# Rescheduling the key-normalisation stages in the gates phase and splitting the last token block's stores

A Trainium2 kernel in raw Bass, reviewed for correctness before it was run.

## The reference

~~~python
import math
import jax, jax.numpy as jnp
from jax import lax
import numpy as np
D_MODEL = 1024
BATCH = 1
SEQ = 2048
DEPTH = 1
HEAD_DIM = 64
MIX_WIDTH = D_MODEL
RWKV_WIDTH = MIX_WIDTH // 2
ATTN_WIDTH = MIX_WIDTH - RWKV_WIDTH
RWKV_HEADS = RWKV_WIDTH // HEAD_DIM
ATTN_Q_HEADS = ATTN_WIDTH // HEAD_DIM
ATTN_KV_HEADS = 2
ATTN_GROUP = ATTN_Q_HEADS // ATTN_KV_HEADS
DECAY_LORA = 64
ICLR_LORA = 64
GATE_LORA = 128
N_DIRS = 2
WINDOW = 128
BLOCK = 128
REL_BUCKETS = 32
REL_MAX_DIST = 128
D_FF = ((8 * D_MODEL // 3 + 127) // 128) * 128
CONV_WIDTH = 3
NORM_EPS = 1e-6
LNX_EPS = 64e-5
RWKV_SPLITS = [RWKV_WIDTH, 2 * RWKV_WIDTH, 3 * RWKV_WIDTH,
               3 * RWKV_WIDTH + DECAY_LORA, 3 * RWKV_WIDTH + DECAY_LORA + ICLR_LORA]
RWKV_COLS = 3 * RWKV_WIDTH + DECAY_LORA + ICLR_LORA + GATE_LORA
KV_COLS = ATTN_KV_HEADS * HEAD_DIM
ATTN_COLS = ATTN_WIDTH + 2 * KV_COLS
N_IN = RWKV_COLS + ATTN_COLS
kernel_name = "hybrid_rwkv7_swa_convglu_encoder"
def rms_norm(x, g, eps=NORM_EPS):
    xf = x.astype(jnp.float32)
    y = xf * lax.rsqrt(jnp.mean(xf * xf, axis=-1, keepdims=True) + eps)
    return (y * g.astype(jnp.float32)).astype(x.dtype)
def t5_bucket(rel):
    nb = REL_BUCKETS // 2
    max_exact = nb // 2
    ret = jnp.where(rel > 0, nb, 0)
    n = jnp.abs(rel)
    large = max_exact + (jnp.log(jnp.maximum(n, 1).astype(jnp.float32) / max_exact)
                         / math.log(REL_MAX_DIST / max_exact) * (nb - max_exact)).astype(jnp.int32)
    large = jnp.minimum(large, nb - 1)
    return ret + jnp.where(n < max_exact, n, large)
def rwkv7_step(S, inp):
    r, w, k, v, a, b = inp
    sa = jnp.einsum('dbhvk,dbhk->dbhv', S, a)
    S = S * w[..., None, :] + sa[..., None] * b[..., None, :] + v[..., :, None] * k[..., None, :]
    y = jnp.einsum('dbhvk,dbhk->dbhv', S, r)
    return S, y
def rwkv7_bidir(p, mu_prev, mu_next, w0, w2, a0, a2, g2, k_k, k_a, r_k, lnx_w, lnx_b):
    B, T, _ = p.shape
    H, N, C = RWKV_HEADS, HEAD_DIM, RWKV_WIDTH
    pf = p.astype(jnp.float32)
    prev = jnp.pad(pf, ((0, 0), (1, 0), (0, 0)))[:, :-1]
    nxt = jnp.pad(pf, ((0, 0), (0, 1), (0, 0)))[:, 1:]
    pf = pf + mu_prev * (prev - pf) + mu_next * (nxt - pf)
    r, k, v, xw, xa, xg = jnp.split(pf, RWKV_SPLITS, axis=-1)
    w_raw = w0[:, None, None, :] + jnp.einsum('btr,drc->dbtc', jnp.tanh(xw), w2)
    decay = jnp.exp(-jnp.exp(-jax.nn.softplus(-w_raw) - 0.5))
    iclr = jax.nn.sigmoid(a0[:, None, None, :] + jnp.einsum('btr,drc->dbtc', xa, a2))
    gate = jax.nn.sigmoid(xg) @ g2
    heads = lambda t: t.reshape(t.shape[:-1] + (H, N))
    kk = heads(k * k_k)
    kk = kk * lax.rsqrt(jnp.sum(kk * kk, axis=-1, keepdims=True) + 1e-12)
    kd = k[None] * (1.0 + (iclr - 1.0) * k_a)
    b = heads(iclr) * kk[None]
    def dirs(t):
        t = jnp.stack([t[0], jnp.flip(t[1], axis=1)])
        return jnp.moveaxis(t, 2, 0)
    shared = lambda t: jnp.broadcast_to(t[None], (N_DIRS,) + t.shape)
    xs = (dirs(shared(heads(r))), dirs(heads(decay)), dirs(heads(kd)),
          dirs(shared(heads(v))), dirs(shared(-kk)), dirs(b))
    S0 = jnp.zeros((N_DIRS, B, H, N, N), jnp.float32)
    _, y = lax.scan(rwkv7_step, S0, xs)
    y = jnp.moveaxis(y, 0, 2)
    y = y[0] + jnp.flip(y[1], axis=1)
    mu = jnp.mean(y, axis=-1, keepdims=True)
    var = jnp.mean(jnp.square(y - mu), axis=-1, keepdims=True)
    y = ((y - mu) * lax.rsqrt(var + LNX_EPS)).reshape(B, T, C) * lnx_w + lnx_b
    bonus = jnp.sum(heads(r) * heads(kd[0] + kd[1]) * r_k, axis=-1, keepdims=True) * heads(v)
    return ((y + bonus.reshape(B, T, C)) * gate).astype(p.dtype)
def banded_attention(q, k, v, q_gain, k_gain, rel_bias, sink):
    B, T, _ = q.shape
    nb = T // BLOCK
    q = rms_norm(q.reshape(B, T, ATTN_Q_HEADS, HEAD_DIM), q_gain)
    k = rms_norm(k.reshape(B, T, ATTN_KV_HEADS, HEAD_DIM), k_gain)
    v = v.reshape(B, T, ATTN_KV_HEADS, HEAD_DIM)
    qb = q.reshape(B, nb, BLOCK, ATTN_KV_HEADS, ATTN_GROUP, HEAD_DIM)
    def windows(t):
        tp = jnp.pad(t, ((0, 0), (BLOCK, BLOCK), (0, 0), (0, 0)))
        tp = tp.reshape(B, nb + 2, BLOCK, ATTN_KV_HEADS, HEAD_DIM)
        return jnp.concatenate([tp[:, :-2], tp[:, 1:-1], tp[:, 2:]], axis=2)
    kw, vw = windows(k), windows(v)
    s = jnp.einsum('bnqhgd,bnkhd->bnhgqk', qb, kw).astype(jnp.float32) * (HEAD_DIM ** -0.5)
    q_off = jnp.arange(BLOCK)[:, None]
    k_off = jnp.arange(3 * BLOCK)[None, :] - BLOCK
    rel = k_off - q_off
    bias = rel_bias[t5_bucket(rel)].astype(jnp.float32)
    bias = jnp.transpose(bias, (2, 0, 1)).reshape(ATTN_KV_HEADS, ATTN_GROUP, BLOCK, 3 * BLOCK)
    k_pos = jnp.arange(nb)[:, None] * BLOCK + k_off
    valid = (jnp.abs(rel) <= WINDOW)[None] & ((k_pos >= 0) & (k_pos < T))[:, None, :]
    s = jnp.where(valid[None, :, None, None], s + bias, -jnp.inf)
    sink_l = sink.astype(jnp.float32).reshape(ATTN_KV_HEADS, ATTN_GROUP)[None, None, :, :, None, None]
    m = jnp.maximum(jnp.max(s, axis=-1, keepdims=True), sink_l)
    pr = jnp.exp(s - m)
    denom = jnp.sum(pr, axis=-1, keepdims=True) + jnp.exp(sink_l - m)
    o = jnp.einsum('bnhgqk,bnkhd->bnqhgd', (pr / denom).astype(v.dtype), vw)
    return o.reshape(B, T, ATTN_WIDTH)
def conv_glu(h, w_up, conv_w, conv_b, w_down):
    T = h.shape[1]
    u = h @ w_up
    pad = CONV_WIDTH // 2
    up = jnp.pad(u, ((0, 0), (pad, pad), (0, 0)))
    u = sum(up[:, i:i + T] * conv_w[i] for i in range(CONV_WIDTH)) + conv_b
    g, val = jnp.split(u, 2, axis=-1)
    return (jax.nn.silu(g) * val) @ w_down
def setup_inputs(seed: int = 0) -> dict:
    key = jax.random.key(seed)
    ks = jax.random.split(key, 26)
    L, C = DEPTH, RWKV_WIDTH
    nrm = lambda k, shape, s: jax.random.normal(k, shape, jnp.float32) * s
    return {
        "x": nrm(ks[0], (BATCH, SEQ, D_MODEL), 1.0),
        "g_mix": 1.0 + nrm(ks[1], (L, D_MODEL), 0.02),
        "w_in": nrm(ks[2], (L, D_MODEL, N_IN), D_MODEL ** -0.5),
        "mu_prev": jax.random.uniform(ks[3], (L, RWKV_COLS), jnp.float32, 0.0, 0.5),
        "mu_next": jax.random.uniform(ks[4], (L, RWKV_COLS), jnp.float32, 0.0, 0.5),
        "w0": jax.random.uniform(ks[5], (L, N_DIRS, C), jnp.float32, -6.5, -1.0),
        "w2": nrm(ks[6], (L, N_DIRS, DECAY_LORA, C), 0.1),
        "a0": nrm(ks[7], (L, N_DIRS, C), 0.3),
        "a2": nrm(ks[8], (L, N_DIRS, ICLR_LORA, C), 0.5 * ICLR_LORA ** -0.5),
        "g2": nrm(ks[9], (L, GATE_LORA, C), GATE_LORA ** -0.5),
        "k_k": 0.85 + nrm(ks[10], (L, C), 0.05),
        "k_a": 1.0 + nrm(ks[11], (L, C), 0.05),
        "r_k": nrm(ks[12], (L, RWKV_HEADS, HEAD_DIM), 0.1),
        "lnx_w": 1.0 + nrm(ks[13], (L, C), 0.02),
        "lnx_b": nrm(ks[14], (L, C), 0.01),
        "q_gain": 1.0 + nrm(ks[15], (L, HEAD_DIM), 0.02),
        "k_gain": 1.0 + nrm(ks[16], (L, HEAD_DIM), 0.02),
        "rel_bias": nrm(ks[17], (REL_BUCKETS, ATTN_Q_HEADS), 0.3),
        "sink": nrm(ks[18], (L, ATTN_Q_HEADS), 0.5),
        "w_out": nrm(ks[19], (L, MIX_WIDTH, D_MODEL), MIX_WIDTH ** -0.5),
        "g_ffn": 1.0 + nrm(ks[20], (L, D_MODEL), 0.02),
        "w_up": nrm(ks[21], (L, D_MODEL, 2 * D_FF), D_MODEL ** -0.5),
        "conv_w": nrm(ks[22], (L, CONV_WIDTH, 2 * D_FF), CONV_WIDTH ** -0.5),
        "conv_b": nrm(ks[23], (L, 2 * D_FF), 0.01),
        "w_down": nrm(ks[24], (L, D_FF, D_MODEL), D_FF ** -0.5),
    }
def reference(x, g_mix, w_in, mu_prev, mu_next, w0, w2, a0, a2, g2, k_k, k_a, r_k, lnx_w, lnx_b,
              q_gain, k_gain, rel_bias, sink, w_out, g_ffn, w_up, conv_w, conv_b, w_down):
    for l in range(DEPTH):
        h = rms_norm(x, g_mix[l])
        proj = h @ w_in[l]
        p_rwkv = proj[..., :RWKV_COLS]
        q = proj[..., RWKV_COLS:RWKV_COLS + ATTN_WIDTH]
        k = proj[..., RWKV_COLS + ATTN_WIDTH:RWKV_COLS + ATTN_WIDTH + KV_COLS]
        v = proj[..., RWKV_COLS + ATTN_WIDTH + KV_COLS:]
        y_rwkv = rwkv7_bidir(p_rwkv, mu_prev[l], mu_next[l], w0[l], w2[l], a0[l], a2[l], g2[l],
                             k_k[l], k_a[l], r_k[l], lnx_w[l], lnx_b[l])
        y_attn = banded_attention(q, k, v, q_gain[l], k_gain[l], rel_bias, sink[l])
        x = x + jnp.concatenate([y_rwkv, y_attn], axis=-1) @ w_out[l]
        x = x + conv_glu(rms_norm(x, g_ffn[l]), w_up[l], conv_w[l], conv_b[l], w_down[l])
    return x
_drawn_inputs = setup_inputs
def setup_inputs(seed=0):
    import zlib
    import numpy as np
    out = dict(_drawn_inputs(seed))
    spreads = {}
    factors = {'g_mix': 3.504,
     'w2': 4.276,
     'lnx_w': 28.062,
     'lnx_b': 60.821,
     'q_gain': 8.0,
     'k_gain': 8.0,
     'rel_bias': 7.87,
     'sink': 8.0,
     'g_ffn': 12.647,
     'conv_b': 24.917}
    for name, (base, spread) in spreads.items():
        noise = np.random.default_rng([zlib.crc32(name.encode()), seed]).standard_normal(out[name].shape)
        drawn = base * np.exp(spread * noise) if base else spread * noise
        out[name] = __import__('jax').numpy.asarray(drawn.astype(out[name].dtype))
    for name, factor in factors.items():
        out[name] = (out[name] * factor).astype(out[name].dtype)
    return out
~~~

## The kernel before

This version passed the check below.

Parts that the change does not touch are left out, as marked.

~~~python
from contextlib import ExitStack
import numpy as np
import concourse.bass as bass
from concourse import mybir
ALU = mybir.AluOpType
ACT = mybir.ActivationFunctionType
AX_X = mybir.AxisListType.X
F32 = mybir.dt.float32
F32R = mybir.dt.float32r
P = 128
T = 2048
DM = 1024
KD = DM // P
NT = 512
TN = T // NT
HD = 64
RW = 512
RU = RW // P
R_TILES = 14
AH = 8
L = 64
NCH = T // L
NB = T // P
FT = 22
EPS = 1e-6
LNX_EPS = 64e-5
KAPPA = float(np.exp(-0.5))
NEG = -1e30
CONST_COLS = dict(ident=128, heads_ones=128, all_ones=128)
MASK_COLS = dict(halves=2, both0=128, both1=128, running0=128, running1=128)
# ... lines 31 to 58 left out
def semaphores(nc, ctx, phase, names):
    return {n: ctx.enter_context(nc.semaphore(f"{phase}_{n}")) for n in names}
# ... lines 61 to 67 left out
STEP = 16
BIAS_COPIES = STEP + P // STEP - 1
def first_block(nc, K):
    QK = AH // 2 + 1
    MT = QK + 1
    ITEMS = TN * MT
    SCALE = {3: range(0, 2), 4: range(2, 5), 5: range(5, 8)}
    HIGH = {4: range(0, 4), 5: range(4, 8)}
    with ExitStack() as ctx:
        sb = lambda n, s, t=F32: ctx.enter_context(nc.sbuf_tensor("first_" + n, s, t))
        ps = lambda n, s: ctx.enter_context(nc.psum_tensor("first_" + n, s, F32))
        S = semaphores(nc, ctx, "first", [
# ... lines 80 to 109 left out
        def slots(eng, body):
            for g in range(ITEMS):
                body(g, g // MT, g % MT)
        with nc.Block() as block:
            @block.sync
            def _(sp):
# ... lines 116 to 133 left out
                def body(g, n, m):
                    if g + 2 < ITEMS:
                        load_w(g + 2)
                    if m == 0 and n + 1 < TN:
# ... lines 138 to 147 left out
            def _(pe):
# ... lines 149 to 190 left out
                slots(pe, body)
                turn_v(ITEMS - 1)
            @block.scalar
            def _(act):
# ... lines 195 to 245 left out
                def body(g, n, m):
                    if g + 1 < ITEMS:
                        split(g + 1)
                    if g >= 1:
# ... lines 250 to 258 left out
                slots(act, body)
                copy_v(ITEMS - 1)
            @block.gpsimd
            def _(pool):
# ... lines 263 to 273 left out
                def body(g, n, m):
                    if g + 1 < ITEMS:
                        split(g + 1)
                    if n + 1 < TN and m >= 3:
# ... lines 278 to 322 left out
def attention_block(nc, K):
    HH = AH // 2
    W = 3 * P
    ITEMS = NB * AH
    PB = 2 * HH
    GROUPS = ITEMS // HH
    SCALE, TURN, WEIGH = 5, 7, 9
    with ExitStack() as ctx:
        sb = lambda n, s: ctx.enter_context(nc.sbuf_tensor("attention_" + n, s, F32))
        ps = lambda n, s: ctx.enter_context(nc.psum_tensor("attention_" + n, s, F32))
        S = semaphores(nc, ctx, "attention", [
# ... lines 334 to 347 left out
        ident = K.const("ident")
        items = [(i, i // AH, i % AH) for i in range(ITEMS)]
        def window(b):
            return (P if b == 0 else 0, 2 * P if b == NB - 1 else W)
# ... lines 352 to 362 left out
        def slots(eng, *stages):
            last = max(lag for lag, _ in stages)
            for i in range(ITEMS + last):
                for lag, stage in stages:
                    if 0 <= i - lag < ITEMS:
                        stage(*items[i - lag])
        with nc.Block() as block:
            @block.sync
            def _(sp):
                rows = K.bias_rows
                def load(b):
                    done(sp, "scored", (b - 1) * AH)
                    for j in range(2):
# ... lines 376 to 378 left out
                sp.wait_ge(S["q_zeroed"], 1)
                load(0)
                load(1)
                for a in range(P // STEP):
                    src = bass.AP(rows.tensor, P - 1 + a * (512 - STEP),
                                  [[511, STEP], [BIAS_COPIES * 512, AH], [1, W]])
                    sp.dma_start(bias[a * STEP:(a + 1) * STEP], src).then_inc(S["bias_in"], 16)
                for b in range(NB):
                    if b + 2 < NB:
                        load(b + 2)
                    for j in range(2):
                        sp.wait_ge(S["out_copied"], 2 * b + j + 1)
# ... lines 391 to 503 left out
def rwkv_project_block(nc, K):
    RKV = 3 * RU
    with ExitStack() as ctx:
        sb = lambda n, s, t=F32: ctx.enter_context(nc.sbuf_tensor("rwkv_project_" + n, s, t))
        S = semaphores(nc, ctx, "rwkv_project", ["padded", "keep_a", "keep_set", "w_in", "w_hi", "w_lo"]
# ... lines 509 to 517 left out
        p_proj = ctx.enter_context(nc.psum_tensor("p_rwkv", [P, 2, TN, NT], F32))
# ... lines 519 to 521 left out
        with nc.Block() as block:
            @block.sync
            def _(sp):
                def load(m):
                    sp.dma_start(w[:, :, :].rearrange("p k c -> p (k c)"),
                                 w_dram[:, bass.ds(m, 1), :]).then_inc(S["w_in"], 16)
                load(0)
                sp.wait_ge(S["w_lo"], 1)
                load(1)
                sp.wait_ge(S["lora_in"], 16)
                for d in range(2):
# ... lines 533 to 537 left out
                with sp.Fori(1, RKV // 2 + 1) as i:
                    for b in range(2):
                        sp.wait_ge(S["w_lo"], i * 2 + b)
                        load(i * 2 + b)
                        sp.wait_ge(S[f"mixed2{b}"], i)
                        sp.dma_start(store[:, bass.ds(i * 2 - 2 + b, 1)].rearrange("p m c t -> p (m c) t"),
# ... lines 544 to 577 left out
                def tile(g, b, first, last):
                    if b == 0:
                        if not first:
                            act.wait_ge(S["projected1"], g * TN)
                        split(g * 2 + 1, 1)
                    elif not last:
                        act.wait_ge(S["projected0"], g * TN + TN)
                        split(g * 2 + 2, 0)
                    for n in range(TN):
                        act.wait_ge(S[f"projected{b}"], g * TN + n + 1)
                        if n == 0 and not first:
                            act.wait_ge(S[f"mixed2{b}"], g)
                        nc.scalar.copy(raw[:, b, 1 + n * NT:1 + (n + 1) * NT],
                                       p_proj[:, b, n]).then_inc(S[f"copied{b}"], 1)
                        if last and b == 1 and n == 1:
                            act.wait_ge(S["mixed20"], R_TILES // 2)
                            nc.scalar.activation(K.xw[0:64, :], mix[0:64, 0], ACT.Tanh).then_inc(S["lora_copied"], 1)
                            nc.scalar.copy(K.xw[64:128, :], mix[64:128, 0]).then_inc(S["lora_copied"], 1)
                pairs(act, tile)
            @block.vector
            def _(dve):
                def split(m, b):
                    dve.wait_ge(S["w_hi"], m + 1)
                    nc.vector.tensor_tensor(w_lo[:, b], w[:, :, :], w_hi[:, b].bitcast(F32),
                                            ALU.subtract).then_inc(S["w_lo"], 1)
                split(0, 0)
                for b in range(2):
                    nc.vector.memset(raw[:, b, 0:T + 2:T + 1], 0.0).then_inc(S["padded"], 1)
                nc.vector.tensor_scalar(keep[:, :], mu_p, -1.0, 1.0, ALU.mult, ALU.add).then_inc(S["keep_a"], 1)
                dve.wait_ge(S["keep_a"], 1)
                nc.vector.tensor_tensor(keep[:, :], keep[:, :], mu_n, ALU.subtract).then_inc(S["keep_set"], 1)
                dve.wait_ge(S["keep_set"], 1)
                def tile(g, b, first, last):
                    m = bass.ds(g * 2 + b, 1)
                    if not (last and b):
                        split(g * 2 + b + 1, 1 - b)
                    if last and b:
                        mixed(g, b, m, K.xg, slice(0, T - NT - 1), TN - 1, 1)
                        mixed(g, b, m, K.xg, slice(T - NT - 1, T), TN, 2)
                    else:
                        mixed(g, b, m, mix[:, b], slice(0, T), TN, 1, not first)
                def mixed(g, b, m, to, at, quarters, nth, reused=False):
                    here, left, right = (slice(at.start + j, at.stop + j) for j in (1, 0, 2))
                    dve.wait_ge(S[f"copied{b}"], g * TN + quarters)
                    if reused:
                        dve.wait_ge(S[f"stored{b}"], g * 16)
                    nc.vector.tensor_scalar(to[:, at], raw[:, b, here], keep[:, m], None,
                                            ALU.mult).then_inc(S[f"mixed0{b}"], 1)
                    dve.wait_ge(S[f"mixed0{b}"], g + nth)
                    nc.vector.scalar_tensor_tensor(out=to[:, at], in0=raw[:, b, left], scalar=mu_p[:, m],
                                                   in1=to[:, at], op0=ALU.mult, op1=ALU.add).then_inc(
                        S[f"mixed1{b}"], 1)
                    dve.wait_ge(S[f"mixed1{b}"], g + nth)
                    nc.vector.scalar_tensor_tensor(out=to[:, at], in0=raw[:, b, right], scalar=mu_n[:, m],
                                                   in1=to[:, at], op0=ALU.mult, op1=ALU.add).then_inc(
                        S[f"mixed2{b}"], 1)
                pairs(dve, tile)
        end_phase(nc, S)
GATES = ("csum0", "b1_0", "kd_0", "kk", "csum1", "b1_1", "kd_1")
GATE = {n: slice(RU * j, RU * j + RU) for j, n in enumerate(GATES)}
def gates_block(nc, K):
    CN = NT // L
    TT = NT // P
    ITEMS = 2 * RU
    RAW_AT = {0: 1, ITEMS + 3: 2, 2 * ITEMS + 3: 3}
    ROOTS_AT = {4: 0, ITEMS + 2: 1, 2 * ITEMS - 1: 2, 3 * ITEMS - 1: 3}
    SUMS_AT = {5: 0, ITEMS + 2: 1, 2 * ITEMS - 1: 2, 3 * ITEMS - 1: 3}
    UNIT_AT = {6: 0, ITEMS + 2: 1, 2 * ITEMS - 1: 2, 3 * ITEMS - 1: 3}
    IRING = 9
    with ExitStack() as ctx:
        sb = lambda n, s: ctx.enter_context(nc.sbuf_tensor("gates_" + n, s, F32))
        ps = lambda n, s: ctx.enter_context(nc.psum_tensor("gates_" + n, s, F32))
        S = semaphores(nc, ctx, "gates", [
            "tok_lora", "iclr_lora", "ss", "csum", "sig", "iclr", "sq", "log", "inv", "row", "kk", "b1",
            "ones", "less", "csum_out", "keep", "kd", "kn", "w_in", "k_in0", "k_in1", "saved0", "saved1"])
        lora = K.lora
        tri = sb("tri", [P, 2, P])
        row = sb("row", [P, T])
        keys = sb("keys", [P, 2, CN, RU, L])
        out = sb("out", [P, 2, CN, len(GATES) * RU, L])
        kk = sb("kk", [P, RU, NT])
        inv = sb("inv", [P, RU, NT])
        iclr = sb("iclr", [P, IRING, NT])
        keep = sb("keep", [P, 2, NT])
        sig = sb("sig", [P, 2, RW])
        less = sb("less", [P, RU])
        p_tok = ps("p_tok", [P, 2, RW])
        p_iclr = ps("p_iclr", [P, 2, NT])
        p_csum = ps("p_csum", [P, 2, RU, P])
        p_ss = ps("p_ss", [P, 2, NT])
        by_chunk = lambda ap: ap.rearrange("p (c t) -> p c t", t=L)
        group = lambda name: GATE[name].start
        items = [(n, i, i // RU, i % RU) for n in range(TN) for i in range(ITEMS)]
        def done(eng, name, n):
            if n > 0:
                eng.wait_ge(S[name], n)
        def out_free(eng, n):
            if n >= 2:
                eng.wait_ge(S[f"saved{n % 2}"], 16 * len(GATES) if n % 2 == 0 else 32)
        with nc.Block() as block:
            @block.sync
            def _(sp):
                src = K.rkv.rearrange("c p m t -> p c (m t)")
                dst = K.gates.rearrange("c p m t -> p c (m t)")
                def load(n):
                    sp.dma_start(keys[:, n % 2].rearrange("p c m t -> p c (m t)"),
                                 src[:, n * CN:(n + 1) * CN, RU * L:2 * RU * L]).then_inc(
                        S[f"k_in{n % 2}"], 16)
                load(0)
                load(1)
                for n in range(TN):
                    def save(first, last):
                        at = slice(group(first) * L, (group(last) + RU) * L)
                        sp.dma_start(dst[:, n * CN:(n + 1) * CN, at],
                                     out[:, n % 2, :, group(first):group(last) + RU].rearrange(
                                         "p c m t -> p c (m t)")).then_inc(S[f"saved{n % 2}"], 16)
                    if n == 0:
                        done(sp, "csum_out", RU)
                        save("csum0", "csum0")
                        done(sp, "kd", RU)
                        save("kd_0", "kd_0")
                        done(sp, "kn", 1)
                        save("kk", "kk")
                        done(sp, "csum_out", ITEMS)
                        save("csum1", "csum1")
                        done(sp, "kd", ITEMS)
                        save("kd_1", "kd_1")
                        done(sp, "kk", 1)
                        load(2)
                        done(sp, "b1", RU)
                        save("b1_0", "b1_0")
                        done(sp, "b1", ITEMS)
                        save("b1_1", "b1_1")
                        continue
                    done(sp, "csum_out", n * ITEMS + RU)
                    done(sp, "b1", n * ITEMS + RU)
                    done(sp, "kd", n * ITEMS + RU)
                    done(sp, "kn", n + 1)
                    save("csum0", "kk")
                    done(sp, "csum_out", (n + 1) * ITEMS)
                    done(sp, "b1", (n + 1) * ITEMS)
                    done(sp, "kd", (n + 1) * ITEMS)
                    if n + 2 < TN:
                        done(sp, "kk", n + 1)
                        load(n + 2)
                    save("csum1", "kd_1")
                sp.wait_ge(S["saved0"], 16 * (len(GATES) + 2))
                sp.wait_ge(S["saved1"], 64)
            @block.tensor
            def _(pe):
                def sums(n):
                    done(pe, "sq", n + 1)
                    for u in range(RU):
                        done(pe, "log", (n * RU + u) // 2)
                        pe.matmul(p_ss[:, u % 2], K.const("heads_ones"), inv[:, u], start=True,
                                  stop=True).then_inc(S["ss"], 1)
                def running(g, n, i, d, t):
                    done(pe, "sig", g + 1)
                    done(pe, "csum_out", g - 1)
                    for u in range(RU):
                        mm = pe.matmul(p_csum[:, g % 2, u], sig[:, g % 2, u * P:(u + 1) * P], tri[:, d],
                                       start=True, stop=True)
                    mm.then_inc(S["csum"], 1)
                for g, (n, i, d, j) in enumerate(items):
                    done(pe, "row", n + 1)
                    done(pe, "ones", min(n, 1) + 1)
                    done(pe, "sig", g - 1)
                    at = n * NT + j * P
                    pe.matmul(p_tok[:, g % 2], row[:, at:at + P], lora[:, d], start=True,
                              stop=True).then_inc(S["tok_lora"], 1)
                    done(pe, "iclr", g - 1)
                    pe.matmul(p_iclr[:, g % 2], lora[:, 2 + d, j * P:(j + 1) * P],
                              K.xw[:, n * NT:(n + 1) * NT], start=True, stop=True).then_inc(S["iclr_lora"], 1)
                    if g == 1:
                        pe.wait_ge(S["w_in"], 16)
                    if g >= 1:
                        running(g - 1, *items[g - 1])
                    if g in SUMS_AT:
                        sums(SUMS_AT[g])
                running(len(items) - 1, *items[-1])
            @block.scalar
            def _(act):
                at = columns_at(MASK_COLS)[0]["running0"][0]
                act.dma_start(tri[:, :, :].rearrange("p d t -> p (d t)"),
                              K.d["masks"][:, at:at + 2 * P]).then_inc(S["w_in"], 16)
                def roots(n):
                    for u in range(0, RU, 2):
                        done(act, "ss", n * RU + u + 2)
                        nc.scalar.activation(inv[:, u:u + 2], p_ss[:, :], ACT.Ln, bias=K.vec("tiny")).then_inc(
                            S["log"], 1)
                        done(act, "log", (n * RU + u) // 2 + 1)
                        nc.scalar.activation(inv[:, u:u + 2], inv[:, u:u + 2], ACT.Exp, scale=-0.5).then_inc(
                            S["inv"], 1)
                for g, (n, i, d, j) in enumerate(items):
                    done(act, "tok_lora", g + 1)
                    done(act, "csum", g - 1)
                    nc.scalar.activation(sig[:, g % 2], p_tok[:, g % 2], ACT.Sigmoid).then_inc(S["sig"], 1)
                    done(act, "iclr_lora", g + 1)
                    done(act, "b1", g - IRING + 1)
                    done(act, "keep", g - IRING + 1)
                    nc.scalar.activation(iclr[:, g % IRING], p_iclr[:, g % 2], ACT.Sigmoid,
                                         bias=K.vec("a0", d * RU + j)).then_inc(S["iclr"], 1)
                    if g < TN:
                        nc.scalar.activation(K.xg[:, g * NT:(g + 1) * NT], K.xg[:, g * NT:(g + 1) * NT], ACT.Sigmoid)
                    if g in ROOTS_AT:
                        act.preload_act_table_set("natural_log_exp_and_others")
                        roots(ROOTS_AT[g])
            @block.gpsimd
            def _(pool):
                def raw(n):
                    pool.wait_ge(S[f"k_in{n % 2}"], 16 * (n // 2 + 1))
                    done(pool, "kn", n)
                    for u in range(RU):
                        op = nc.gpsimd.tensor_tensor(
                            by_chunk(kk[:, u]), keys[:, n % 2, :, u, :],
                            K.vec("k_k", u).unsqueeze(2).to_broadcast([P, CN, L]), ALU.mult)
                    op.then_inc(S["kk"], 1)
                    done(pool, "kk", n + 1)
                    nc.gpsimd.tensor_tensor(inv[:, :, :], kk[:, :, :], kk[:, :, :], ALU.mult).then_inc(S["sq"], 1)
                raw(0)
                for g, (n, i, d, u) in enumerate(items):
                    if g in RAW_AT:
                        raw(RAW_AT[g])
                    done(pool, "iclr", g + 1)
                    done(pool, "kn", n + 1)
                    out_free(pool, n)
                    nc.gpsimd.tensor_tensor(out[:, n % 2, :, group(f"b1_{d}") + u, :], by_chunk(iclr[:, g % IRING]),
                                            out[:, n % 2, :, group("kk") + u, :], ALU.mult).then_inc(S["b1"], 1)
            @block.vector
            def _(dve):
                nc.vector.memset(row[64:128, 0:NT], 1.0).then_inc(S["ones"], 1)
                nc.vector.tensor_scalar(less[:, :], K.vec("k_a"), -1.0, 1.0, ALU.mult, ALU.add).then_inc(
                    S["less"], 1)
                def copy_row(n):
                    at = slice(n * NT, (n + 1) * NT)
                    nc.vector.tensor_copy(row[0:64, at], K.xw[0:64, at]).then_inc(S["row"], 1)
                def unit(n):
                    out_free(dve, n)
                    for u in range(RU):
                        done(dve, "inv", (n * RU + u) // 2 + 1)
                        op = nc.vector.tensor_tensor(out[:, n % 2, :, group("kk") + u, :], by_chunk(kk[:, u]),
                                                     by_chunk(inv[:, u]), ALU.mult)
                    op.then_inc(S["kn"], 1)
                def times_k(g, n, i, d, u):
                    done(dve, "keep", g + 1)
                    nc.vector.tensor_tensor(out[:, n % 2, :, group(f"kd_{d}") + u, :],
                                            by_chunk(keep[:, g % 2]), keys[:, n % 2, :, u, :],
                                            ALU.mult).then_inc(S["kd"], 1)
                def sums_out(g, n, i, d, t):
                    done(dve, "csum", g + 1)
                    chunks = P // L
                    nc.vector.tensor_copy(
                        out[:, n % 2, t * chunks:(t + 1) * chunks, GATE[f"csum{d}"], :],
                        p_csum[:, g % 2].rearrange("p u (c t) -> p c u t", t=L)).then_inc(S["csum_out"], 1)
                dve.wait_ge(S["less"], 1)
                copy_row(0)
                for g, (n, i, d, u) in enumerate(items):
                    if g == 1:
                        nc.vector.memset(row[64:128, NT:], 1.0).then_inc(S["ones"], 1)
                        for m in range(1, TN):
                            copy_row(m)
                    if i == 0:
                        dve.wait_ge(S[f"k_in{n % 2}"], 16 * (n // 2 + 1))
                    done(dve, "iclr", g + 1)
                    done(dve, "kd", g - 1)
                    nc.vector.tensor_scalar(keep[:, g % 2], iclr[:, g % IRING], K.vec("k_a", u), less[:, u:u + 1],
                                            ALU.mult, ALU.add).then_inc(S["keep"], 1)
                    times_k(g, n, i, d, u)
                    sums_out(g, n, i, d, u)
                    if g in UNIT_AT:
                        unit(UNIT_AT[g])
        end_phase(nc, S)
def recurrence_block(nc, K):
    LAG = 8
    RING = LAG + 1
    GROUP = 4
    NG = NCH // GROUP
    BL = 32
    PARTS = (0.31, 0.62, 0.93, 1.0)
    SLOTS = range(-LAG - 1, NCH)
    live = lambda c: 0 <= c < NCH
    TURNS = 3
    turns = lambda c: range(max(0, (c + LAG) * TURNS), min(NCH // 2, (c + LAG + 1) * TURNS))
    with ExitStack() as ctx:
        def sb(n, *s):
            return [ctx.enter_context(nc.sbuf_tensor(f"rec_{n}{d}", [P, *s], F32)) for d in range(2)]
        def one(n, *s):
            return ctx.enter_context(nc.sbuf_tensor("rec_" + n, [P, *s], F32))
        S = {}
        for n in ("in_even", "in_odd", "v_even", "v_odd", "y_even", "y_odd", "raw_even", "raw_odd", "kept_even",
                  "kept_odd",
                  "dec", "grow", "g_copied", "x_copied", "u_copied", "m_copied", "tok_copied", "v_copied", "y_copied",
                  "spread", "ar", "diag_a", "diag_b", "ak_masked", "rb_masked", "h_added", "h_decayed",
                  "merged", "b", "k", "gram", "cross", "corner", "x", "u", "h", "ak", "rb", "tok", "y", "v"):
            S[n] = [ctx.enter_context(nc.semaphore(f"rec_{n}{d}")) for d in range(2)]
        G = {n: ctx.enter_context(nc.semaphore("rec_" + n)) for n in
             ("init", "dec_set", "mask_in", "turned", "solved", "returned", "step", "eye_zero", "eye_set", "first_quarter_in")}
        INIT = 6 + 2 * 4
        inp = [K.inp[:, d] for d in range(2)]
        dec = sb("dec", RU, L + 2)
        grow = sb("grow", 2, RU, L)
        ar = sb("ar", RING, RU, 2 * L)
        bt = sb("b", RING, RU, L)
        kt = sb("k", RING, RU, L)
        dec_end = sb("dec_end", NCH, RU)
        ring_g = sb("g", RING, RU, L)
        akrk = sb("akrk", 2, RU, 2 * L)
        rb = sb("rb", 2, RU, L)
        toks = sb("toks", RU, 2, L)
        raw_v = lambda d, r: toks[d][:, :, r % 2]
        vtok = sb("vtok", 2, RU, L)
        xs = sb("xs", RU, L)
        us = sb("us", RU, L)
        H = sb("H", 2, RU, L)
        ys = sb("ys", 2, RU, L)
        Z = sb("Z", RU, L)
        side = sb("side", RU, L)
        low = sb("low", RU, L)
        E = one("E", 2 * GROUP * RU, BL)
        W = one("W", BL, BL)
        V = one("V", BL, BL)
        part = one("part", BL * BL // 4)
        upper = one("upper", 2 * GROUP * RU, BL)
        lower = one("lower", 2 * GROUP * RU, BL)
        mask_at, mask_cols = columns_at(MASK_COLS)
        masks = one("masks", mask_at["running0"][0])
        mask_of = lambda n: masks[:, mask_at[n][0]:mask_at[n][1]]
        bank = [[ctx.enter_context(nc.psum_tensor(f"rec_bank{j}{d}", [P, RU, P], F32)) for j in range(4)]
# ... lines 906 to 908 left out
        GROUPS = (("csum", "b1", "kd", "kk"), ("kk", "csum", "b1", "kd"))
        FIRST = (0, 3)
# ... lines 911 to 915 left out
        HALVES = [slice(0, 64), slice(64, 128)]
        DIRS = range(2)
# ... lines 918 to 948 left out
        with nc.Block() as block:
            @block.sync
            def _(sp):
                gat_dram = K.gates.rearrange("c p m t -> p c (m t)")
                rkv_dram = K.rkv.rearrange("c p m t -> p c (m t)")
                def load(f):
                    for d in DIRS:
                        done(sp, "ar", d, f - 1)
# ... lines 957 to 981 left out
                def first_quarter():
# ... lines 983 to 987 left out
                    for d in DIRS:
# ... lines 989 to 991 left out
                        sp.dma_start(mix_keys(K, d).rearrange("p c m t -> p c (m t)"),
                                     gat_dram[:, chunks, cols.start * L:cols.stop * L]).then_inc(
                            G["first_quarter_in"], 16)
                load(0)
                sp.dma_start(masks[:, :], K.d["masks"][:, 0:mask_at["running0"][0]]).then_inc(G["mask_in"], 16)
                load(1)
                for r in range(2):
                    load_raw(r)
                for c in SLOTS:
                    if c + LAG + 2 >= 2 and live(c + LAG + 2):
                        load(c + LAG + 2)
                    for r in turns(c):
                        if r + 2 < NCH // 2:
# ... lines 1005 to 1022 left out
            def _(pe):
# ... lines 1024 to 1080 left out
                def tok_part(c, d):
                    done(pe, "v_copied", d, NCH // 2)
                    done(pe, "tok_copied", d, c)
                    B = bank[d][3].rearrange("p u (j t) -> p u j t", j=2)
# ... lines 1085 to 1199 left out
            def _(pool):
                tt = nc.gpsimd.tensor_tensor
                def keys(f, d):
                    done(pool, "grow", d, f + 1)
                    done(pool, "y", d, f - RING + 1)
                    tt(bt[d][:, f % RING], given(d, f, "b1"), grow[d][:, f % 2], ALU.mult).then_inc(S["b"][d], 1)
                    tt(kt[d][:, f % RING], given(d, f, "kd"), grow[d][:, f % 2], ALU.mult).then_inc(S["k"][d], 1)
                for d in DIRS:
                    nc.gpsimd.memset(ring_g[d][:, :, :, 0:BL], 0.0).then_inc(G["init"], 1)
# ... lines 1209 to 1218 left out
            def _(dve):
                tt = nc.vector.tensor_tensor
                half = lambda j: mask_of("halves")[:, j:j + 1]
                STEPS = 2 * (BL - 1)
# ... lines 1223 to 1228 left out
                def scaled(f, d):
                    done(dve, "dec", d, f + 1)
                    done(dve, "y", d, f - RING + 1)
                    nc.vector.scalar_tensor_tensor(out=ar[d][:, f % RING, :, 0:L], in0=given(d, f, "kk"),
                                                   scalar=-1.0, in1=dec[d][:, :, 2 * d:2 * d + L],
                                                   op0=ALU.mult, op1=ALU.mult)
# ... lines 1235 to 1321 left out
def mix_block(nc, K):
    CN = NT // L
    EARLY = 6
    LATE = 2
    SLOTS = TN * KD
    with ExitStack() as ctx:
        sb = lambda n, s, t=F32: ctx.enter_context(nc.sbuf_tensor("mix_" + n, s, t))
        ps = lambda n, s: ctx.enter_context(nc.psum_tensor("mix_" + n, s, F32))
        S = semaphores(nc, ctx, "mix", [
            "g2_in", "w_in0", "w_in1", "w_hi", "w_lo", "y_in", "k_in", "v_in", "a_in", "x_in0", "x_in1", "x_in2",
            "saved0", "saved1", "saved2", "both", "key0", "mean", "centred", "squared", "key1",
            "square_mean", "dot", "gate", "log", "inv", "norm0", "bonus", "with_bonus", "gated", "hi", "lo",
            "used", "summed", "added", "x_squared", "gathered", "total", "total_root", "total_inv",
# ... lines 1335 to 1354 left out
        ORDER = list(range(RU, KD)) + list(range(RU))
# ... lines 1356 to 1360 left out
        AHEAD = (TN - 1) * KD + 1
# ... lines 1362 to 1378 left out
        with nc.Block() as block:
            @block.sync
            def _(sp):
# ... lines 1382 to 1444 left out
                for b in range(3):
                    sp.wait_ge(S[f"saved{b}"], 16 * len(range(b, SLOTS, 3)))
            @block.tensor
            def _(pe):
                ones = K.const("heads_ones")
                def mean(g, n, u):
                    done(pe, "both", g + 1)
                    done(pe, "centred", g)
                    pe.matmul(by_chunk(p_mean[:, :]), ones, y[:, 0, :, u], start=True, stop=True).then_inc(
                        S["mean"], 1)
                def sums(g, n, u):
                    done(pe, "squared", g + 1)
                    done(pe, "log", g)
# ... lines 1458 to 1487 left out
                for s in slots:
                    if s >= 0:
                        project(s)
                    stage(s, mean)
                    stage(s - 1, sums)
                    if s > KD and s % KD == 1:
                        norm(s // KD - 1)
# ... lines 1495 to 1570 left out
            def _(pool):
                tt = nc.gpsimd.tensor_tensor
                def sums(g, n, u):
                    done(pool, "y_in", 32 * (n + 1))
                    tt(y[:, 0, :, u], y[:, 0, :, u], y[:, 1, :, u], ALU.add).then_inc(S["both"], 1)
# ... lines 1576 to 1592 left out
                for s in slots:
                    stage(s + 1, sums)
                    for k in ahead(s, 1):
                        if k % 4 < 2:
# ... lines 1597 to 1688 left out
def up_block(nc, K):
    with ExitStack() as ctx:
        sb = lambda n, s, t=F32: ctx.enter_context(nc.sbuf_tensor("up_" + n, s, t))
# ... lines 1692 to 1694 left out
        S = semaphores(nc, ctx, "up", by_dve + by_act + by_pe + [
# ... lines 1696 to 1708 left out
        EARLY, LATE = slice(0, T - NT - 1), slice(T - NT - 1, T)
# ... lines 1710 to 1714 left out
        with nc.Block() as block:
            @block.sync
            def _(sp):
                sp.sem_inc(S["saved"], 16)
                sp.sem_inc(S["w_in"], 32)
                def load(item):
                    sp.dma_start(w[:, :, :].rearrange("p k c -> p (k c)"),
                                 w_dram[:, bass.ds(item, 1), :]).then_inc(S["w_in"], 16)
# ... lines 1723 to 1733 left out
                def first():
                    load_x(TN - 1)
                    for half in range(2):
                        sp.wait_ge(S["w_lo"], half + 2)
                        load(half + 2)
                    store(0, False)
                def body(j, last):
                    if not last:
                        for half in range(2):
                            sp.wait_ge(S["w_lo"], j * 2 + half + 2)
                            load(j * 2 + half + 2)
                    store(j, last)
                    if last:
# ... lines 1747 to 1897 left out
def down_block(nc, K):
    SLOTS = FT // 2
    with ExitStack() as ctx:
        sb = lambda n, s, t=F32: ctx.enter_context(nc.sbuf_tensor("down_" + n, s, t))
        S = semaphores(nc, ctx, "down", [f"w_in{k}" for k in range(FT)] + [f"act_in{k}" for k in range(SLOTS)]
# ... lines 1903 to 1911 left out
        p_d = ctx.enter_context(nc.psum_tensor("down_p", [P, KD, NT], F32))
# ... lines 1913 to 2006 left out
VECS = dict(eps=1, g_mix=KD, g_ffn=KD, mu_prev=R_TILES, mu_next=R_TILES, q_gain=1, k_gain=1, k_k=RU, k_a=RU,
            r_k=RU, lnx_w=RU, lnx_b=RU, w0=2 * RU, a0=2 * RU, sink=AH, tiny=1, ln_eps=1,
            conv_w=3 * 2 * FT, conv_b=2 * FT)
def build(nc, d, out):
    K = Kit()
# ... lines 2012 to 2017 left out
    K.bias_rows = nc.dram_tensor("bias_rows", [AH, BIAS_COPIES, 512], F32, kind=d["_scratch"]).ap()
    K.rkv = nc.dram_tensor("rkv_chunks", [NCH, P, 3 * RU, L], F32, kind=d["_scratch"]).ap()
    K.gates = nc.dram_tensor("gate_chunks", [NCH, P, len(GATES) * RU, L], F32, kind=d["_scratch"]).ap()
    K.q_dram = nc.dram_tensor("q_dram", [P, AH // 2, T], F32, kind=d["_scratch"]).ap()
    K.v_chunks = nc.dram_tensor("v_chunks", [NCH, P, RU * L], F32, kind=d["_scratch"]).ap()
    K.attn_out = nc.dram_tensor("attn_out", [P, RU, T], F32, kind=d["_scratch"]).ap()
    K.y_dirs = nc.dram_tensor("y_dirs", [2, NCH, P, RU * L], F32, kind=d["_scratch"]).ap()
    K.x2_dram = nc.dram_tensor("x2_dram", [KD, P, T], F32, kind=d["_scratch"]).ap()
    K.act_out = nc.dram_tensor("act_out", [FT, P, T], F32, kind=d["_scratch"]).ap()
    with ExitStack() as ctx:
        sb = lambda n, s: ctx.enter_context(nc.sbuf_tensor(n, s, F32))
# ... lines 2029 to 2034 left out
def phases(nc, K):
    hold = lambda n, s, t=F32, side="left": nc.sbuf_tensor(n, s, t, side=side)
# ... lines 2037 to 2059 left out
    with (hold("up_w_hi", [P, 2, KD, P], F32R) as K.up_hi, hold("h2_hi", later, F32R) as K.h_hi,
          hold("h2_lo", later, F32R) as K.h_lo, hold("up_w", [P, 2, KD, P]) as K.up_w,
          hold("up_con", [P, 2, T]) as K.up_con, nc.psum_tensor("up_p", [P, 2, TN, NT], F32) as K.up_p):
# ... lines 2063 to 2069 left out
def kernel(**inputs):
# ... lines 2071 to 2115 left out
    for name, a in laid.items():
        a = _np.ascontiguousarray(a)
        arrays[f"in_{name}"] = a
        d[name] = nc.dram_tensor(f"in_{name}", a.shape, _mybir.dt.from_np(a.dtype), kind="ExternalInput").ap()
    out = nc.dram_tensor("out_dram", (KD, 128, T), _mybir.dt.float32, kind="ExternalOutput").ap()
# ... lines 2121 to 2124 left out
~~~

## The change

The change moves the raw-key, sum-of-squares, root and unit-vector stages of `gates_block` to other item numbers. The normalisation of blocks 2 and 3 now runs a few items into the block instead of just before it, and the matmul sums share the table `ROOTS_AT` with the roots. Because the first vector writes to a reused `out` half can now come before `unit`, the vector engine takes its own `out_free` wait at the start of each block. The last block's results are stored group by group, as the first block's already were, so that the closing stores start earlier and the phase's tail is shorter.

~~~diff
--- before.py
+++ after.py
@@ -638,12 +638,11 @@
 def gates_block(nc, K):
     CN = NT // L
     TT = NT // P
     ITEMS = 2 * RU
-    RAW_AT = {0: 1, ITEMS + 3: 2, 2 * ITEMS + 3: 3}
-    ROOTS_AT = {4: 0, ITEMS + 2: 1, 2 * ITEMS - 1: 2, 3 * ITEMS - 1: 3}
-    SUMS_AT = {5: 0, ITEMS + 2: 1, 2 * ITEMS - 1: 2, 3 * ITEMS - 1: 3}
-    UNIT_AT = {6: 0, ITEMS + 2: 1, 2 * ITEMS - 1: 2, 3 * ITEMS - 1: 3}
+    RAW_AT = {0: 1, ITEMS: 2, 2 * ITEMS: 3}
+    ROOTS_AT = {ITEMS - 1: 0, ITEMS + 4: 1, 2 * ITEMS + 3: 2, 3 * ITEMS + 3: 3}
+    UNIT_AT = {ITEMS: 0, ITEMS + 5: 1, 2 * ITEMS + 4: 2, 3 * ITEMS + 4: 3}
     IRING = 9
     with ExitStack() as ctx:
         sb = lambda n, s: ctx.enter_context(nc.sbuf_tensor("gates_" + n, s, F32))
         ps = lambda n, s: ctx.enter_context(nc.psum_tensor("gates_" + n, s, F32))
@@ -690,24 +689,29 @@
                         at = slice(group(first) * L, (group(last) + RU) * L)
                         sp.dma_start(dst[:, n * CN:(n + 1) * CN, at],
                                      out[:, n % 2, :, group(first):group(last) + RU].rearrange(
                                          "p c m t -> p c (m t)")).then_inc(S[f"saved{n % 2}"], 16)
-                    if n == 0:
-                        done(sp, "csum_out", RU)
+                    if n in (0, TN - 1):
+                        ends = n * ITEMS + RU, (n + 1) * ITEMS
+                        done(sp, "csum_out", ends[0])
                         save("csum0", "csum0")
-                        done(sp, "kd", RU)
+                        done(sp, "kd", ends[0])
                         save("kd_0", "kd_0")
-                        done(sp, "kn", 1)
+                        done(sp, "kn", n + 1)
                         save("kk", "kk")
-                        done(sp, "csum_out", ITEMS)
+                        if n == TN - 1:
+                            done(sp, "b1", ends[0])
+                            save("b1_0", "b1_0")
+                        done(sp, "csum_out", ends[1])
                         save("csum1", "csum1")
-                        done(sp, "kd", ITEMS)
+                        done(sp, "kd", ends[1])
                         save("kd_1", "kd_1")
-                        done(sp, "kk", 1)
-                        load(2)
-                        done(sp, "b1", RU)
-                        save("b1_0", "b1_0")
-                        done(sp, "b1", ITEMS)
+                        if n == 0:
+                            done(sp, "kk", 1)
+                            load(2)
+                            done(sp, "b1", ends[0])
+                            save("b1_0", "b1_0")
+                        done(sp, "b1", ends[1])
                         save("b1_1", "b1_1")
                         continue
                     done(sp, "csum_out", n * ITEMS + RU)
                     done(sp, "b1", n * ITEMS + RU)
@@ -721,9 +725,9 @@
                         done(sp, "kk", n + 1)
                         load(n + 2)
                     save("csum1", "kd_1")
                 sp.wait_ge(S["saved0"], 16 * (len(GATES) + 2))
-                sp.wait_ge(S["saved1"], 64)
+                sp.wait_ge(S["saved1"], 16 * (len(GATES) + 2))
             @block.tensor
             def _(pe):
                 def sums(n):
                     done(pe, "sq", n + 1)
@@ -751,10 +755,10 @@
                     if g == 1:
                         pe.wait_ge(S["w_in"], 16)
                     if g >= 1:
                         running(g - 1, *items[g - 1])
-                    if g in SUMS_AT:
-                        sums(SUMS_AT[g])
+                    if g in ROOTS_AT:
+                        sums(ROOTS_AT[g])
                 running(len(items) - 1, *items[-1])
             @block.scalar
             def _(act):
                 at = columns_at(MASK_COLS)[0]["running0"][0]
@@ -836,8 +840,9 @@
                         nc.vector.memset(row[64:128, NT:], 1.0).then_inc(S["ones"], 1)
                         for m in range(1, TN):
                             copy_row(m)
                     if i == 0:
+                        out_free(dve, n)
                         dve.wait_ge(S[f"k_in{n % 2}"], 16 * (n // 2 + 1))
                     done(dve, "iclr", g + 1)
                     done(dve, "kd", g - 1)
                     nc.vector.tensor_scalar(keep[:, g % 2], iclr[:, g % IRING], K.vec("k_a", u), less[:, u:u + 1],
~~~

## The check

The check is the build for the chip, then a run in the instruction-level simulator with its race detector on. The run must end, and the outputs must be finite and agree with the reference within bounds. The ways it can end:

A. it passes
B. a data race: two accesses to the same memory (SBUF, PSUM or DRAM) that nothing orders, a PSUM bank conflict among them
C. a semaphore race: a wait that different increments can meet, or an increment or clear that is not ordered with a wait and can change what the wait sees
D. deadlock or hang: instructions wait on each other for ever, whether the build finds the cycle, the simulator stops, or the run times out
E. NaN or inf turns up in an output or on the way
F. wrong values: finite, but they differ from the reference by more than the check allows
G. a read of memory that was never written or still holds another tile's data, or an access out of bounds
H. the build refuses the kernel: no space, an operand or instruction that the hardware rules do not allow, or a check of the builder such as low-precision accumulation
I. the chip stops the program with an error

## The review, before the run

Sizes: `TN` = 4, `ITEMS` = 8, 32 items, `IRING` = 9. New tables: raw at {0:1, 8:2, 16:3}, sums and roots at {7:0, 12:1, 19:2, 27:3}, unit at {8:0, 13:1, 20:2, 28:3}.

**Deadlock, the first risk, since `unit` now runs late.**
- Block 0: Pool sits in `raw(1)` until `kn` is 1, so no `b1` exists until DVE ends item 8. ACT's `done(act, "b1", g - IRING + 1)` asks for 0 at g=8 and 1 at g=9, so `iclr` 0 to 8 are made without Pool's `b1`. DVE item 8 needs `iclr` 9 and `csum` 9. The latter is `running(8)` in PE's g=9, needing `sig` 9 (ACT g=8) and `csum_out` 7. `roots(0)` ended at ACT g=7. It closes exactly; a ring of 8 would have hung.
- Block 1: `sums(1)` at PE g=12 needs `sq` 2, from `raw(1)` after `kn` 1. `unit(1)` at DVE g=13 needs `iclr` 14 (so `b1` 5) and `csum` 14. Pool supplies `b1` 1 to 8 before it blocks in `raw(2)`.
- Block 2: `raw(2)` needs `kn` 2 and `k_in0` 32. SP reaches `load(2)` after `kn` 1, `csum_out` 8, `kd` 8 and `kk` 1, ahead of its `b1` waits. `unit(2)` at g=20 needs ACT g=20, hence `b1` 12, which follows `raw(2)`.
- Block 3: `raw(3)` needs `kn` 3 and `load(3)`, which waits for `b1` 16; those precede `raw(3)` on Pool. ACT g=25 needs `b1` 17, after `raw(3)`. `unit(3)` at g=28 needs `b1` 20 and `sq` 4. No cycle.

**`out`, two halves.** Previously `unit(2)` at g=15 and `unit(3)` at g=23 guarded the half before DVE's writes at 16 and 24. Now `unit` follows them, and the added `out_free(dve, n)` under `if i == 0` takes over.
- At g=16 it asks `saved0` for 112, the seven stores of block 0; their last needs `b1` 8, available before Pool's g=8.
- At g=24 it asks `saved1` for 32, block 1's two stores, needing `b1` 16.
- Both values also cover Pool's reads of the old `kk` group, since the b1 stores follow every `b1`.

**Stores of block 3.** Waits are 28 then 32 on `csum_out`, `kd` and `b1`, with `kn` 4. All seven groups are stored once, each after its writer. `saved1` ends at 32 + 112 = 144, matching `16 * (len(GATES) + 2)`; `saved0` is 112 + 32 = 144.

**Semaphore ambiguity, the place deserving least trust.** Block 3's csum0 and kd_0 stores can raise `saved1` while Pool at g=24 or DVE in `unit(3)` still waits for 32. Those stores start only after `csum_out` 28, which follows DVE's own wait for 32 at g=24. DVE has therefore already observed the value. Pool waits for `kn` 4 first, so it inherits that order. Later increments cannot stand in for block 1's. The old code already had such an overlap: after `b1` 28, Pool's g=28 to 31 repeated the wait while a store was incrementing.

**`kk` and `inv`, single buffers.** `raw(n)` waits for `kn` n, so `unit(n-1)` has read both. PE reads squares after `sq`; `Ln` overwrites after `ss`; `Exp` waits for `log`; `unit` waits for `inv`.

**`keys`.** `load(2)` follows `kk` 1 and `kd` 8; `load(3)` follows `kk` 2 and `kd` 16. All readers are finished.

**Rings.** `iclr` slot reuse waits for both `b1` and `keep` at g-8. `keep`, `sig`, `p_tok`, `p_iclr` and `p_csum` keep their two-deep waits.

**PSUM.** `p_ss` is rewritten only after the `log` covering both banks. Allocation is unchanged at eight banks.

**Other.** No live use of `SUMS_AT` remains in the block. Arithmetic, shapes and dtypes are untouched. The table preload still sits directly before each `roots`.

Chances: A 0.90, B 0.03, C 0.03, D 0.02, E 0.003, F 0.01, G 0.004, H 0.002, I 0.001.
Forecast: A.

## The result

The version passed the check. It also gave the right result on a Trainium2 chip.

## An earlier try

An earlier version of this change failed with a data race:

~~~text
RaceCondition: Single-core race (core 0)
WRITE(gates_out) without proper synchronization with prior op READ(gates_out) that updates gates_saved1 to 32, but this WRITE only waited on gates_saved1 >= 16 since its last clear or decrement (32 increments before that are not counted). The prior op is SDMA packets on HWDGE queue of SP (qSPDynamicHW) engines 0,1,2,3,4,5,6,7,8,9,10,11,12,13,14,15 (#228 on engine 0).
Prior Instruction I-5744 :  SP DMACopy out=[dt.float32@gate_chunks_set+1836032:[[1792, 128], [229376, 8], [1, 768]]] in=[dt.float32@gates_out_set+15360:[[28672, 128], [1792, 8], [1, 768]]] queue=qSPDynamicHW mode=Copy oob_is_err=True cce_op=AluOpType.bypass single_packet=False ant_dge_precooked=True  update:S[gates_saved1]+=16
Current Instruction I-6814 : DVE TensorTensor wait:S[gates_keep]>=29 out=[dt.float32@gates_out_set+15872:[[28672, 128], [1792, 8], [1, 64]]] in=[dt.float32@gates_keep_set:[[1024, 128], [1, 512]], dt.float32@gates_keys_set+2048:[[4096, 128], [256, 8], [1, 64]]] op=AluOpType.mult  update:S[gates_kd]++1
~~~

From that version to this one:

~~~diff
--- before.py
+++ after.py
@@ -835,18 +835,19 @@
                         p_csum[:, g % 2].rearrange("p u (c t) -> p c u t", t=L)).then_inc(S["csum_out"], 1)
                 dve.wait_ge(S["less"], 1)
                 copy_row(0)
                 for g, (n, i, d, u) in enumerate(items):
                     if g == 1:
                         nc.vector.memset(row[64:128, NT:], 1.0).then_inc(S["ones"], 1)
                         for m in range(1, TN):
                             copy_row(m)
                     if i == 0:
+                        out_free(dve, n)
                         dve.wait_ge(S[f"k_in{n % 2}"], 16 * (n // 2 + 1))
                     done(dve, "iclr", g + 1)
                     done(dve, "kd", g - 1)
                     nc.vector.tensor_scalar(keep[:, g % 2], iclr[:, g % IRING], K.vec("k_a", u), less[:, u:u + 1],
                                             ALU.mult, ALU.add).then_inc(S["keep"], 1)
                     times_k(g, n, i, d, u)
                     sums_out(g, n, i, d, u)
                     if g in UNIT_AT:
                         unit(UNIT_AT[g])
~~~

## Which parts matter

Each of these was run through the same check:

- the change without its part at lines 642 to 645 (from `RAW_AT = {0: 1, ITEMS + 3: 2, 2 * ITEMS + 3: 3}`) of the kernel before: passed the check
- the change without its part at lines 694 to 709 (from `if n == 0:`) of the kernel before: deadlocked ("DeadlockException: Deadlock detected! / simulate(): machine quiescent with 5 timeline(s) still parked — deadlock: /   core 0 I-6844: parked on SemWait { wait: SyncWait { sync_type: semaphore, id: 122, ant_name: Some("gates_saved1"), wait_mode: sem_ge_imm, wait_value: Some(144), wait_reg: None }, receive_overhead_ns: 0 }")
- the change without its part at lines 725 to 725 (from `sp.wait_ge(S["saved1"], 64)`) of the kernel before: read memory that it had not written, or went out of bounds ("RuntimeError: Attempt to read data for sbuf tensor gates_out (id: 47) accessed memory that's potentially conflicting with /   - rec_g0 (line 868, ")

## Why

The version holds because each store, load and buffer half still has a wait behind it, and the late `unit` fits the `iclr` ring exactly.

**DVE's writes into a reused half of `out`.** The old `UNIT_AT` put `unit(2)` at item 15 and `unit(3)` at item 23. The `out_free` call inside `unit` therefore came before the block's first writes at items 16 and 24. The new table puts them at 20 and 28, after `times_k` and `sums_out` of those items. The added `out_free(dve, n)` under `if i == 0` restores the order, asking `saved0` for 112 at item 16 and `saved1` for 32 at item 24.

The earlier try lacked only this line, and it raced. The reported write waits `gates_keep]>=29`, and `done(dve, "keep", g + 1)` makes that item 28. Its offset is 15872 - 14336 = 1536 = 24 * 64, the first `kd_1` group of half 1. The read starts at 1024 in that half, which is `csum1`, and takes 768 elements, so it is block 1's `save("csum1", "kd_1")`. `unit(3)` also runs in item 28, but after `times_k`, so its wait came too late.

**Totals.** Block 1 makes two stores on `saved1` and block 3 makes seven: 32 + 112 = 144, which is `16 * (len(GATES) + 2)`.
- With block 3's stores left at two, `saved1` stops at 64. SP is the waiter, at the closing `sp.wait_ge` after its loop. The only increments come from `save` calls earlier in that same loop, so nothing can still arrive. The run parked on 144.
- With the closing wait left at 64, SP has issued all seven stores when it reaches the wait, yet the wait asks for only 32 of their 112 increments. The phase can end with stores still reading `gates_out`. The run stopped on that tensor conflicting with `rec_g0`, a tensor of the recurrence.

**Deadlock through `kn`.** Pool at item 0 enters `raw(1)`, which needs `kn` 1, so no `b1` exists until `unit(0)` at DVE item 8. DVE item 8 needs `iclr` 9, from ACT item 8, whose `done(act, "b1", g - IRING + 1)` asks for 0. With `unit(0)` one item later, DVE would need `iclr` 10. ACT would then wait for `b1` 1, Pool for `kn` 1, and DVE for ACT. That variant, like `IRING` = 8, was not run.

**Early increments on `saved1`.** Block 3's first stores need `csum_out` 28, which comes after DVE's wait for 32 at item 24. Pool asks for `kn` 4 before its own `out_free`, and `unit(3)` comes after DVE's wait. So block 3 cannot stand in for block 1.

**Single buffers.** `raw(n)` waits for `kn` n before it overwrites `kk` and `inv`. `load(2)` and `load(3)` follow the `kd` and `kk` counts of the last readers of `keys`.

**The tables are not needed for correctness.** With the old tables and the rest of the change, the kernel passed.

**Not settled.** The race report credits the write with `gates_saved1 >= 16`, and no message shown says where that came from; `load(3)`, whose `k_in1` count DVE waits for at item 24, is issued between block 1's two stores. It names one pair only, at item 28; item 16 came earlier in DVE's order, also without the new line, and was not reported in that run. No run shown measures any gain in speed.

## On a chip

This version also gave the right result on a Trainium2 chip, so what stays open is timing on other runs rather than legality. The Trainium skill's page "DMA: Bandwidth & Descriptors" says that when two DMAs in flight share a semaphore, a wait can be met before the earlier one has fully landed. Block 3's seven stores share `saved1`, but by the code the only waits on it are 32, which is met before those stores start, and the full total of 144.

## The review in hindsight

The forecast was right. The deciding step was: "Previously `unit(2)` at g=15 and `unit(3)` at g=23 guarded the half before DVE's writes at 16 and 24. Now `unit` follows them, and the added `out_free(dve, n)` under `if i == 0` takes over." The earlier try confirms that this one line separates a race from a pass.

The review also counted `saved1` to 144. The two runs with a part left out show that the stores and the closing wait must change together. It traced the `kn` chain with real counts and found that the late `unit(0)` just fits the ring of 9; its remark that a ring of 8 would hang was not run.

It gave least trust to early increments on `saved1` rather than to the DVE guard where the earlier try actually failed. It closed both with lines of code, so this cost nothing.

## What to carry to other kernels

When a stage is moved later in an engine's order, check whether it carried a wait that guarded other writes of that engine. If it did, and no other wait already covers those writes, a covering wait has to come before the first of them that is left unordered, as `out_free(dve, n)` does here. When one store is split into several, recount every wait on its semaphore: a final wait that is too high hangs, and one that is too low can let the next phase take memory still being read.
